# A change to a kernel

A Trainium2 kernel in raw Bass. Each change is traced through the code before it is run; then its result is given, and at the end why.

## The inputs

From the reference program:

~~~python
D_MODEL = 1024
BATCH = 1
SEQ = 1024
DEPTH = 1
DEC_BATCH = 1
DEC_SEQ = 32
PAST_LEN = 256
CHUNK = 64
N_META = 16
A_HEADS = 8
A_KV_HEADS = 2
A_GROUP = A_HEADS // A_KV_HEADS
A_HEAD_DIM = 64
A_Q = A_HEADS * A_HEAD_DIM
A_KV = A_KV_HEADS * A_HEAD_DIM
IDX_HEADS = 8
IDX_DIM = 64
IDX_Q = IDX_HEADS * IDX_DIM
TOPK_MAX = 256
Q_BLOCK = 128
B_HEADS = 4
B_KEY_DIM = 128
B_VAL_DIM = 128
B_KW = B_HEADS * B_KEY_DIM
B_WIDTH = B_HEADS * B_VAL_DIM
REC_BLOCK = 16
D_FF = 2816
ALPHA = (2.0 * DEPTH) ** 0.25
BETA = (8.0 * DEPTH) ** -0.25
LN_EPS = 1e-5
RMS_EPS = 1e-6
NEG_INF = -1e30
IN_SPLIT = (A_Q, A_KV, A_KV, IDX_Q, IDX_DIM, IDX_HEADS, B_KW, B_KW, B_WIDTH, B_WIDTH, D_MODEL, D_MODEL)
IN_TOTAL = A_Q + 2 * A_KV + IDX_Q + IDX_DIM + IDX_HEADS + 2 * B_KW + 2 * B_WIDTH + 2 * D_MODEL
kernel_name = 'hybrid_dsa_hgrn2_streaming_step'
_drawn_inputs = setup_inputs
def setup_inputs(seed: int = 0) -> dict:
    key = jax.random.key(seed)
    ks = iter(jax.random.split(key, 64))
    def nrm(shape, scale=1.0):
        return jax.random.normal(next(ks), shape, jnp.float32) * scale
    din = D_MODEL ** -0.5
    in_scales = (din, din, din * BETA, din, din, din, din, din, din * BETA, din, din, din)
    w_in = jnp.concatenate([nrm((DEPTH, D_MODEL, n), s) for n, s in zip(IN_SPLIT, in_scales)], axis=-1)
    return {
        'x_prompt': nrm((BATCH, SEQ, D_MODEL)),
        'x_sample': nrm((DEC_BATCH, DEC_SEQ, D_MODEL)),
        'cache_k': nrm((DEPTH, DEC_BATCH, PAST_LEN, A_KV_HEADS, A_HEAD_DIM)),
        'cache_v': nrm((DEPTH, DEC_BATCH, PAST_LEN, A_KV_HEADS, A_HEAD_DIM), BETA),
        'cache_kidx': nrm((DEPTH, DEC_BATCH, PAST_LEN, IDX_DIM)),
        'state_hgrn': nrm((DEPTH, DEC_BATCH, B_HEADS, B_KEY_DIM, B_VAL_DIM), 0.5),
        'meta': nrm((N_META, D_MODEL)),
        'ln1_g': 1.0 + nrm((DEPTH, D_MODEL), 0.02),
        'ln1_b': nrm((DEPTH, D_MODEL), 0.02),
        'ffn1_wg': nrm((DEPTH, D_MODEL, D_FF), din),
        'ffn1_wu': nrm((DEPTH, D_MODEL, D_FF), din),
        'ffn1_wd': nrm((DEPTH, D_FF, D_MODEL), (D_FF ** -0.5) * BETA),
        'w_in': w_in,
        'lb_param': nrm((DEPTH + 1, B_KW), 0.1),
        'g_norm': 1.0 + nrm((DEPTH, B_HEADS, B_VAL_DIM), 0.02),
        'w_a_proj': nrm((DEPTH, A_Q, D_MODEL), (A_Q ** -0.5) * BETA),
        'w_b_proj': nrm((DEPTH, B_WIDTH, D_MODEL), (B_WIDTH ** -0.5) * BETA),
        'w_out': nrm((DEPTH, D_MODEL, D_MODEL), din * BETA),
        'ln2_g': 1.0 + nrm((DEPTH, D_MODEL), 0.02),
        'ln2_b': nrm((DEPTH, D_MODEL), 0.02),
        'ffn2_wg': nrm((DEPTH, D_MODEL, D_FF), din),
        'ffn2_wu': nrm((DEPTH, D_MODEL, D_FF), din),
        'ffn2_wd': nrm((DEPTH, D_FF, D_MODEL), (D_FF ** -0.5) * BETA),
        'ln3_g': 1.0 + nrm((DEPTH, D_MODEL), 0.02),
        'ln3_b': nrm((DEPTH, D_MODEL), 0.02),
    }
def setup_inputs(seed=0):
    import zlib
    import numpy as np
    out = dict(_drawn_inputs(seed))
    spreads = {}
    factors = {'cache_k': 5.162,
     'cache_v': 3.524,
     'cache_kidx': 3.097,
     'state_hgrn': 3.796,
     'g_norm': 33.451,
     'ln2_g': 7.743,
     'ln2_b': 16.633,
     'ln3_g': 22.963,
     'ln3_b': 23.809}
    for name, (base, spread) in spreads.items():
        noise = np.random.default_rng([zlib.crc32(name.encode()), seed]).standard_normal(out[name].shape)
        drawn = base * np.exp(spread * noise) if base else spread * noise
        out[name] = __import__('jax').numpy.asarray(drawn.astype(out[name].dtype))
    for name, factor in factors.items():
        out[name] = (out[name] * factor).astype(out[name].dtype)
    return out
~~~

## The kernel

This version passes the check below. Parts that the changes do not touch are left out, as marked.

~~~python
from contextlib import ExitStack
import concourse.bass as bass
from concourse import mybir
F32 = mybir.dt.float32
F32R = mybir.dt.float32r
BF16 = mybir.dt.bfloat16
I32 = mybir.dt.int32
ALU = mybir.AluOpType
ACT = mybir.ActivationFunctionType
AX = mybir.AxisListType
P = 128
D = 1024
KD = D // P
N_META, SEQ, DEC, PAST = 16, 1024, 32, 256
LP = N_META + SEQ
T = LP + DEC
# ... lines 17 to 23 left out
HEADS, DH = 8, 64
QB = 128
NB = SEQ // QB
TOPK = 256
TOPK_S = (PAST + DEC) // 4
NS = PAST + DEC
BH, DK = 4, 128
RB = 80
NRB = LP // RB
# ... lines 33 to 47 left out
class Core:
    def __init__(self, nc):
        self.nc, self.sems = nc, []
    def sem(self, name):
        self.sems.append(self.nc.alloc_semaphore(name=name))
        return self.sems[-1]
# ... lines 54 to 57 left out
    def sb(self, stack, name, shape, dtype=F32):
        return stack.enter_context(self.nc.sbuf_tensor(name, shape, dtype))
    def ps(self, stack, name, shape):
        return stack.enter_context(self.nc.psum_tensor(name, shape, F32))
# ... lines 62 to 130 left out
        sb = lambda n, s: c.sb(st, f"{name}_{n}", s)
        self.gamma, self.beta, self.eps, self.ones = sb("gamma", [P, KD]), sb("beta", [P, KD]), sb("eps", [P, 1]), sb("ones", [P, P])
        self.sd, self.rstd = sb("sd", [P, 358]), sb("rstd", [P, 358])
        self.sq = sb("sq", [P, 2, 2, 358]) if scratch is None else scratch
# ... lines 135 to 216 left out
def ffn(c, dram, name, norm_name=None):
# ... lines 218 to 221 left out
    with ExitStack() as st:
        sb = lambda n, s, d=F32: c.sb(st, f"{name}_{n}", s, d)
        sem = lambda n: c.sem(f"{name}_{n}")
# ... lines 225 to 232 left out
        gate = sb("gate", [P, 2, 358])
# ... lines 234 to 411 left out
def last_norm(c, dram, name):
    nc = c.nc
    NT = len(TT)
    with ExitStack() as st:
        sb = lambda n, s, d=F32: c.sb(st, f"{name}_{n}", s, d)
        sem = lambda n: c.sem(f"{name}_{n}")
# ... lines 418 to 422 left out
        gb_in, eps_set, turned, stat, aggr, sqrt, recip, norm, scaled, shifted = (
# ... lines 424 to 493 left out
class QueryStack:
    def __init__(self, c, name, stack, pairs):
        self.stack, self.pairs = stack, pairs
        self.hi_done, self.lo_done, self.crossed = (c.sem(f"{name}_{n}") for n in ("qhi", "qlo", "qx"))
    def parts(self, n, tile):
        for i, head in enumerate(self.pairs[n]):
            here, there = (slice(0, DH), slice(DH, P)) if i == 0 else (slice(DH, P), slice(0, DH))
            for at, t0, w in QUERY_COLS:
                yield here, there, head, slice(at, at + w), tile[here, t0:t0 + w]
    def heads(self, act, n, tile):
        for here, _, head, cols, q in self.parts(n, tile):
            act.activation(self.stack[here, head, cols], q, ACT.Copy).then_inc(self.hi_done, 1)
    def rests(self, dve, n, tile):
        for i, (here, _, head, cols, q) in enumerate(self.parts(n, tile)):
            dve.wait_ge(self.hi_done, 4 * n + i + 1)
            dve.tensor_tensor(q, q, self.stack[here, head, cols].bitcast(F32), ALU.subtract).then_inc(self.lo_done, 1)
        for i, (_, there, head, cols, q) in enumerate(self.parts(n, tile)):
            dve.wait_ge(self.lo_done, 4 * n + i + 1)
            dve.tensor_copy(self.stack[there, head, cols], q).then_inc(self.crossed, 1)
def product_stacked(pe, out, queries, k_hi, k_lo):
    pe.matmul(out, queries, k_hi, start=True, stop=False)
    return pe.matmul(out, queries, k_lo, start=False, stop=True)
class Projection:
    def __init__(self, c, st, name, w, tiles, banks):
        self.c, self.w, self.tiles, self.banks = c, w.rearrange("(k p) m -> p k m", p=P), tiles, banks
        self.raw = c.sb(st, f"{name}_raw", [P, 2, KD, P])
        self.hi = c.sb(st, f"{name}_hi", [P, 2, KD, P], F32R)
        self.lo = c.sb(st, f"{name}_lo", [P, 2, KD, P], F32R)
        self.ps = [c.ps(st, f"{name}_ps{i}", [P, 512]) for i in range(banks)]
        self.loaded = [c.sem(f"{name}_loaded{i}") for i in range(2)]
        self.hi_done, self.lo_done, self.mm, self.drained = (
            c.sem(f"{name}_{n}") for n in ("hi_done", "lo_done", "mm", "drained"))
# ... lines 526 to 532 left out
    def split_hi(self, act, n):
# ... lines 534 to 536 left out
        act.activation(self.hi[:, n % 2], self.raw[:, n % 2], ACT.Copy).then_inc(self.hi_done, 1)
    def split_lo(self, pool, n):
        pool.wait_ge(self.hi_done, n + 1)
        pool.tensor_tensor(self.lo[:, n % 2], self.raw[:, n % 2], self.hi[:, n % 2].bitcast(F32),
                           ALU.subtract).then_inc(self.lo_done, 1)
# ... lines 542 to 551 left out
    def drain(self, act, n, i, outs, func=ACT.Copy, scale=1.0):
# ... lines 553 to 566 left out
SPILLED = [(col, j, func) for col, m, func in ((C_BI, 4, ACT.Copy), (C_BG, 4, ACT.Silu), (C_GA, 8, ACT.Sigmoid),
                                               (C_GB, 8, ACT.Sigmoid)) for j in range(m)]
SP_BI, SP_BG, SP_GA, SP_GB = 0, 4, 8, 16
def index_and_project(c, dram):
# ... lines 571 to 582 left out
    with ExitStack() as st:
        sb = lambda n, s, d=F32: c.sb(st, f"ix_{n}", s, d)
        sem = lambda n: c.sem(f"ix_{n}")
# ... lines 586 to 588 left out
        ks_t = sb("ks_t", [P, NS])
        ks_hi, ks_lo = sb("ks_hi", [P, NS], F32R), sb("ks_lo", [P, NS], F32R)
        k_hi, k_lo = c.k_hi, c.k_lo
        queries = QueryStack(c, "ix", c.q_stack, [(2 * j, 2 * j + 1) for j in range(4)])
        k_hi_done, k_lo_done, ks_hi_done, ks_lo_done = (sem(n) for n in ("khi", "klo", "kshi", "kslo"))
# ... lines 594 to 604 left out
        ps_s = [c.ps(st, f"ix_ps{i}", [P, 512]) for i in range(3)]
        ki_turned, ki_done, ki_out = sem("ki_turned"), sem("ki_done"), sem("ki_out")
        kidx_in, wi_turned, wi_done, kidx_mm, ks_done, k_crossed = (
            sem(n) for n in ("kidx_in", "wi_mm", "wi", "kidx_mm", "ks", "kx"))
        s_mm, relu_done, acc_done = sem("s_mm"), sem("relu"), sem("acc")
        qs_set, dist_set, d = sem("qs"), sem("dist"), sem("d")
        spilled = [sem(f"spilled{i}") for i in range(3)]
        norm = Norm(c, st, "ln1", ps_s, 4.0 * LN_EPS,
                    scratch[:, 0:4 * 358].rearrange("p (a b t) -> p a b t", a=2, b=2))
        h_out = [sem(f"h_out{i}") for i in range(3)]
# ... lines 615 to 622 left out
        blocks = [(n, b, QB) for n, b in enumerate(range(1, NB))] + [(NB - 1, "s", DEC)]
# ... lines 624 to 626 left out
        with nc.Block() as block:
# ... lines 628 to 647 left out
            def _(pool):
                norm.constants(pool)
                pool.iota(dist[:].bitcast(I32), [[-1, LP]], base=LP - P, channel_multiplier=1).then_inc(dist_set, 1)
# ... lines 651 to 659 left out
            def _(pe):
# ... lines 661 to 688 left out
                pe.wait_ge(queries.crossed, 16)
                pe.wait_ge(k_crossed, 2)
# ... lines 691 to 693 left out
                for n, (b, h, k0, w) in enumerate(units):
                    if n >= 3:
                        pe.wait_ge(relu_done, n - 2)
                    at, hi, lo = (0, ks_hi, ks_lo) if b == "s" else (DEC + QB * b, k_hi, k_lo)
                    product_stacked(pe, ps_s[n % 3][:, 0:w], c.q_stack[:, h, at:at + QB], hi[:, k0:k0 + w],
                                    lo[:, k0:k0 + w]).then_inc(s_mm, 1)
# ... lines 700 to 705 left out
            def _(act):
# ... lines 707 to 721 left out
                for n in range(NI):
# ... lines 723 to 729 left out
                    else:
                        act.activation(k_hi[0:DH], ik, ACT.Copy).then_inc(k_hi_done, 1)
                def drain(n, i):
# ... lines 733 to 735 left out
                    elif m < 8:
                        pr.drain(act, n, i, c.aq[:, m - 4, :], scale=qscale[:, m - 4:m - 3])
                    elif m < 10:
                        pr.drain(act, n, i, c.ak if m == 8 else c.av)
# ... lines 740 to 746 left out
                act.wait_ge(queries.crossed, 16)
                for n, (b, h, k0, w) in enumerate(units):
                    m = DEC if b == "s" else QB
                    act.wait_ge(s_mm, n + 1)
                    if n >= 3:
                        act.wait_ge(acc_done, n - 2)
                    act.activation(relu[0:m, n % 3, 0:w], ps_s[n % 3][0:m, 0:w], ACT.Relu).then_inc(relu_done, 1)
# ... lines 754 to 756 left out
                for n in range(NI + EARLY // 3, NTL):
# ... lines 758 to 764 left out
                    if m >= 0:
                        pr.wait_drained(act, n)
                        act.dma_start(c.spill[m], c.y[:, 5 + m % 3, :]).then_inc(spilled[m % 3], 16)
# ... lines 768 to 770 left out
            def _(dve):
# ... lines 772 to 780 left out
                dve.tensor_copy(ks_t[:, 0:PAST], ps_misc[:, P:3 * P]).then_inc(ks_done, 1)
                pr.wait_drained(dve, NI - 1)
                dve.tensor_copy(ks_t[0:DH, PAST:NS], ik[:, LP:T]).then_inc(ks_done, 1)
                dve.tensor_copy(ks_t[DH:P, PAST:NS], ik[:, LP:T]).then_inc(ks_done, 1)
                dve.wait_ge(k_hi_done, 1)
                dve.tensor_tensor(k_lo[0:DH], ik, k_hi[0:DH].bitcast(F32), ALU.subtract).then_inc(k_lo_done, 1)
                dve.tensor_copy(k_hi[DH:P], k_hi[0:DH]).then_inc(k_crossed, 1)
                dve.wait_ge(k_lo_done, 1)
                dve.tensor_copy(k_lo[DH:P], k_lo[0:DH]).then_inc(k_crossed, 1)
                dve.wait_ge(ks_done, 3)
                dve.tensor_copy(ks_hi[:], ks_t[:]).then_inc(ks_hi_done, 1)
                dve.wait_ge(ks_hi_done, 1)
                dve.tensor_tensor(ks_lo[:], ks_t[:], ks_hi[:].bitcast(F32), ALU.subtract).then_inc(ks_lo_done, 1)
# ... lines 794 to 796 left out
                dve.tensor_scalar(wi[:, 1:NB, :], turned[:, 0:NB - 1, 0:HEADS], scale, None, ALU.mult).then_inc(wi_done, 1)
                dve.tensor_scalar(wi[0:DEC, NB, :], turned[0:DEC, NB - 1, 0:HEADS], scale, None, ALU.mult).then_inc(wi_done, 1)
                dve.wait_ge(ki_turned, 1)
                for t, (t0, n) in enumerate(TT):
                    bank = pr.ps[3] if t < 8 else ps_misc
                    dve.tensor_copy(ki_tok[0:n, t, :], bank[0:n, t % 8 * DH:(t % 8 + 1) * DH]).then_inc(ki_done, 1)
                dve.wait_ge(wi_done, 2)
                for n, (b, h, k0, w) in enumerate(units):
# ... lines 805 to 810 left out
                    else:
                        dve.wait_ge(acc_done, index[(b, h - 1, k0)] + 1)
# ... lines 813 to 860 left out
                with dve.Fori(0, 31) as r:
# ... lines 862 to 873 left out
                    dve.wait_ge(d, r * per + (at + 1 + len(blocks)))
                    dve.tensor_scalar(take[:], cnt[:], TOPK - 0.5, bit_f[:, 0:1], ALU.is_ge, ALU.mult).then_inc(d, 1)
                    dve.wait_ge(d, r * per + (at + 2 + len(blocks)))
# ... lines 877 to 888 left out
                for n, b, rows in blocks:
# ... lines 890 to 892 left out
                    z0 = LP - P - PAST if b == "s" else LP - P - N_META - QB * b
# ... lines 894 to 900 left out
                    step(dve.scalar_tensor_tensor(out=r_, in0=s, scalar=thr[0:rows, n:n + 1], in1=r_,
                                                  op0=ALU.is_lt, op1=ALU.add))
                    settled()
                    step(dve.scalar_tensor_tensor(out=s, in0=r_, scalar=FAR, in1=dist[0:rows, z0:z0 + keys],
                                                  op0=ALU.mult, op1=ALU.add))
                    settled()
# ... lines 907 to 916 stand in the diff
            att.append(("V", n - 1))
            if (n - 1) % HEADS == 1 and n > HEADS:
                att.append(("X", (n - 1) // HEADS - 1))
    att.append(("X", att_blocks - 1))
    rec = [("g", h) for h in range(BH)] + [("e", q) for q in range(2 * 4 * BH)] + [("G", 0)]
# ... lines 922 to 924 left out
    rec += [("n", h) for h in range(BH)]
    out, done = [], 0
    for i, part in enumerate(att):
        out.append(part)
        share = (i + 1) / len(att) * 1.12
        while done < len(rec) and (done + 1) / len(rec) <= share:
            out.append(rec[done])
            done += 1
    return out + rec[done:]
def mixers(c, dram):
    nc = c.nc
    NT = len(TT)
    blocks = []
# ... lines 938 to 947 left out
    order = pass_order(len(blocks), NRT)
    piece_at, turn_at = {}, {}
    n_piece = n_turn = 0
    for what, n in order:
        if what == "S":
            piece_at[n] = n_piece
            n_piece += len(pieces(blocks[units[n][0]][2]))
        elif what == "T":
            tiles = (blocks[units[n][0]][2] + P - 1) // P
            turn_at["T", n] = n_turn
            n_turn += (tiles + 3) // 4
        elif what == "X":
            turn_at["X", n] = n_turn
            n_turn += 1
    fx, vals, rq = c.y[:, 0:4, :], c.y[:, 4:8, :], c.rq
    def token_span(m):
        return (m * RB, RB) if m < NRB else (LP, DEC)
    with ExitStack() as st:
        sb = lambda n, s, d=F32: c.sb(st, f"mx_{n}", s, d)
        sem = lambda n: c.sem(f"mx_{n}")
# ... lines 968 to 973 stand in the diff
        total, inv = sb("total", [P, 2, HEADS]), sb("inv", [P, HEADS])
        o_tok = sb("o_tok", [P, HEADS * DH])
        ps_s = [c.ps(st, f"mx_s{i}", [P, 512]) for i in range(2)]
        ps_t = [c.ps(st, f"mx_t{i}", [P, 512]) for i in range(2)]
        ps_o = c.ps(st, "mx_o", [P, 512])
        cache_in, kv_out = sem("cache"), sem("kv_out")
# ... lines 980 to 991 stand in the diff
        causal = sb("causal", [RB, BH, RB])
        state = sb("state", [P, 2, BH * DK])
        grown_state, sample_state = sb("gstate", [P, BH * DK]), sb("sstate", [P, BH * DK])
        ps_kv, ps_ao, ps_u = (c.ps(st, f"mx_r{n}", [P, 512]) for n in ("kv", "ao", "u"))
        ps_n = (ps_ao, ps_kv, ps_u)
        vals_in, gate_in, lb_in, st_in, st_out, cst = (sem(n) for n in ("vals", "gate", "lb", "st_in", "st_out", "cst"))
        diff_done, sig_done, ln_done, rest_done, d, scanned, grown, scaled, g_done = (
            sem(n) for n in ("diff", "sig", "ln", "rest", "d", "scan", "grown", "scaled", "g"))
        turned, ktok_done, vtok_done, att_mm, att_done, out_mm, out_done, st_mm, sum_done, st_done = (
            sem(n) for n in ("rturn", "rk", "rv", "amm", "att", "omm", "out", "smm", "sum", "state"))
        sq_done, r_mm, rms_done, rinv_done, on_done, gated, bounded = (
            sem(n) for n in ("sq", "r_mm", "rms", "rinv", "on", "gated", "bounded"))
        quarters = [(h, q * (T // 4)) for h in range(BH) for q in range(4)]
        NQ = len(quarters)
        prep = []
        for src, dst in ((c.ak, k_tok), (c.av, v_tok)):
            prep += [(src[:, t0:t0 + n], dst[0:n, t, :], n) for t, (t0, n) in enumerate(TT)]
        prep += [(c.av[:, LP:T], cv_tok[0:DEC, 2, :], DEC)]
        prep += [(ck_tok[:, n, :], ks_t[:, n * P:(n + 1) * P], P) for n in range(2)]
        def per_block(t):
            return t[:, 0:LP].rearrange("p (n t) -> p n t", t=RB)
        def by_head(t):
            return t.rearrange("p (h x) -> p h x", h=BH)
        with nc.Block() as block:
            @block.sync
            def _(sp):
                for r in range(2):
                    sp.dma_start(lbp[:, r, :], dram["lb_param"][r].rearrange("(h k) -> k h", k=DK),
                                 allow_slow_non_contiguous=True).then_inc(lb_in, 16)
                sp.dma_start(ck_tok[:], dram["cache_k"].rearrange("(n p) m -> p n m", p=P)).then_inc(cache_in, 16)
# ... lines 1022 to 1032 stand in the diff
                sp.dma_start(dram["new_state_s"].rearrange("h k v -> k h v"), by_head(state[:, NRT % 2])).then_inc(st_out, 16)
                sp.wait_ge(st_out, 32)
                sp.wait_ge(kv_out, n_out)
            @block.gpsimd
            def _(pool):
                pool.memset(keep[:], 1.0).then_inc(cst, 1)
# ... lines 1039 to 1043 left out
                pool.memset(keep[:, LP:LP + 1], 0.0).then_inc(cst, 1)
                pool.affine_select(out=causal[:], in_=causal[:], compare_op=ALU.is_ge, fill=0.0, base=0,
                                   pattern=[[0, BH], [1, RB]], channel_multiplier=-1).then_inc(cst, 1)
                def square(h):
                    for i, (t0, w) in enumerate(CHUNKS):
                        if h >= 1:
                            pool.wait_ge(r_mm, 3 * h + i - 2)
                        pool.tensor_tensor(sq[:, i, 0:w], rq[:, h, t0:t0 + w], rq[:, h, t0:t0 + w], ALU.mult).then_inc(sq_done, 1)
                pool.wait_ge(out_done, NRT)
                pool.wait_ge(gate_in, 32)
                square(0)
                for h in range(BH):
                    if h + 1 < BH:
                        square(h + 1)
                    for i, (t0, w) in enumerate(CHUNKS):
                        out = rq[:, h, t0:t0 + w]
                        pool.wait_ge(on_done, 3 * h + i + 1)
                        pool.tensor_tensor(out, out, gate[:, h, t0:t0 + w], ALU.mult).then_inc(gated, 1)
            @block.tensor
            def _(pe):
                pe.wait_ge(cache_in, 32)
                for m, (src, dst, rows) in enumerate(prep):
                    if m >= 2:
# ... lines 1067 to 1083 stand in the diff
                    pe.wait_ge(exp_done, n + 1)
                    tiles = (keys + P - 1) // P
                    for j, k in enumerate(range(0, tiles, 4)):
                        x = turn_at["T", n] + j
                        if x >= 2:
                            pe.wait_ge(t_done, x - 1)
                        for i in range(k, min(k + 4, tiles)):
                            r = min(P, keys - i * P)
                            mm = pe.transpose(ps_t[x % 2][0:r, (i - k) * QB:(i - k) * QB + m],
                                              prob[0:m, n % (LOOK + 1), i * P:i * P + r], c.ident[0:m, 0:m])
                        mm.then_inc(t_mm, 1)
                def values(n):
                    b, h = units[n]
                    q0, m, keys, prompt, _ = blocks[b]
# ... lines 1098 to 1100 left out
                    vt = v_tok if prompt else cv_tok
                    kv = slice(DH * (h // 4), DH * (h // 4) + DH)
# ... lines 1103 to 1117 left out
                for what, n in order:
# ... lines 1119 to 1126 left out
                    elif what in "kv":
                        t0, w = token_span(n)
                        if what == "k":
                            pe.wait_ge(scaled, 2 * NQ)
# ... lines 1131 to 1155 left out
                    elif what == "o":
# ... lines 1157 to 1160 left out
                        src = state[:, n % 2] if n < NRB else sample_state
                        for h in range(BH):
                            head = slice(h * DK, (h + 1) * DK)
                            out = ps_ao[:, h * w:(h + 1) * w]
                            pe.matmul(out, src[:, head], rq[:, h, t0:t0 + w], start=True, stop=False)
                            mm = pe.matmul(out, rv_tok[0:w, n % 2, head], att[0:w, n % 2, h * w:(h + 1) * w],
                                           start=False, stop=True)
                        mm.then_inc(out_mm, 1)
                    elif what == "n":
# ... lines 1170 to 1172 left out
                            pe.wait_ge(sum_done, NRT)
                        for i, (t0, w) in enumerate(CHUNKS):
                            pe.wait_ge(sq_done, 3 * n + i + 1)
                            if n >= 1:
                                pe.wait_ge(rms_done, 3 * n + i - 2)
# ... lines 1178 to 1183 stand in the diff
                    act.activation(kk[:, h, :], fx[:, h, :], ACT.Sigmoid, scale=-1.0).then_inc(sig_done, 1)
                act.wait_ge(sig_done, 1 + BH)
                for h in range(BH):
                    act.activation(fx[:, h, :], fx[:, h, :], ACT.Sigmoid).then_inc(sig_done, 1)
                act.wait_ge(sig_done, 1 + 2 * BH)
                act.wait_ge(rest_done, 1)
                for h in range(BH):
                    act.activation(fx[:, h, :], fx[:, h, :], ACT.Ln, scale=rest[:, h:h + 1],
                                   bias=lb[:, h:h + 1]).then_inc(ln_done, 1)
                def softmax(n):
                    b, h = units[n]
                    m, keys = blocks[b][1], blocks[b][2]
# ... lines 1196 to 1198 left out
                    act.activation(prob[0:m, n % (LOOK + 1), 0:keys], prob[0:m, n % (LOOK + 1), 0:keys], ACT.Exp, bias=bias[0:m, n % 2:n % 2 + 1],
                                   scale=2.0 ** -(h + 1), accum_out=total[0:m, b % 2, h:h + 1]).then_inc(exp_done, 1)
                def keep_turned(n):
                    b, h = units[n]
                    m, keys = blocks[b][1], blocks[b][2]
                    tiles = (keys + P - 1) // P
                    for j, k in enumerate(range(0, tiles, 4)):
# ... lines 1206 to 1210 left out
                        full = min(cnt, keys // P - k)
                        if full:
                            ins = act.activation(prob_t[:, n % 2, k:k + full, 0:m],
                                                 ps_t[x % 2][:, 0:full * QB].rearrange("p (k q) -> p k q", q=QB)[:, :, 0:m], ACT.Copy)
                        if full < cnt:
                            r = keys - (k + full) * P
# ... lines 1217 to 1223 stand in the diff
                    elif what == "X":
                        q0, m = blocks[n][0:2]
                        x = turn_at["X", n]
                        act.wait_ge(t_mm, x + 1)
                        act.activation(c.aq[:, :, q0:q0 + m], ps_t[x % 2][:].rearrange("p (j q) -> p j q", j=4)[:, :, 0:m],
                                       ACT.Copy).then_inc(t_done, 1)
                    elif what == "e":
                        h, t0 = quarters[n % NQ]
                        act.wait_ge(scanned, h + 1)
                        if n >= 2:
                            act.wait_ge(scaled, n - 1)
                        act.activation(grow[:, n % 2, :], fx[:, h, t0:t0 + T // 4], ACT.Exp,
                                       scale=1.0 if n < NQ else -1.0).then_inc(grown, 1)
                    elif what == "G":
                        act.wait_ge(g_done, 1)
                        act.activation(g[:], g[:], ACT.Exp).then_inc(g_done, 1)
                    elif what in "kv":
                        t0, w = token_span(n)
                        act.wait_ge(turned, 2 * n + (1 if what == "k" else 2))
# ... lines 1243 to 1245 left out
                        dst, done = (rk_tok, ktok_done) if what == "k" else (rv_tok, vtok_done)
                        act.activation(dst[0:w, n % 2, :], ps_kv[0:w, :], ACT.Copy).then_inc(done, 1)
                    elif what == "n":
                        for i, (t0, w) in enumerate(CHUNKS):
# ... lines 1250 to 1252 left out
                            act.activation(rms[:, i, 0:w], ps_n[i][:, 0:w], ACT.Sqrt, bias=eps[:]).then_inc(rms_done, 1)
            @block.vector
            def _(dve):
                dve.wait_ge(lb_in, 32)
                dve.tensor_tensor(lbp[:, 2, :], lbp[:, 0, :], lbp[:, 1, :], ALU.subtract).then_inc(diff_done, 1)
                for m, (src, dst, rows) in enumerate(prep):
# ... lines 1259 to 1264 stand in the diff
                dve.wait_ge(cst, 7)
                def sums(h):
                    base = 7 * h
                    dve.wait_ge(sig_done, 2 + h)
                    dve.tensor_scalar(kk[:, h, :], kk[:, h, :], rest[:, h:h + 1], None, ALU.mult).then_inc(d, 1)
                    dve.wait_ge(ln_done, h + 1)
                    dve.tensor_tensor_scan(fx[:, h, :], keep[:], fx[:, h, :], 0.0, ALU.mult, ALU.add).then_inc(d, 1)
                    dve.wait_ge(d, base + 2)
                    rows = per_block(fx[:, h, :])
                    for out, a, b in ((b_mid, RB // 2, LP + DEC // 2), (b_end, RB - 1, T - 1)):
                        dve.tensor_copy(out[:, h, 0:NRB], rows[:, :, a]).then_inc(d, 1)
                        dve.tensor_copy(out[:, h, NRB:NRT], fx[:, h, b:b + 1]).then_inc(d, 1)
                    dve.wait_ge(d, base + 6)
                    dve.tensor_scalar(fx[:, h, LP:T], fx[:, h, LP:T], b_mid[:, h, NRB:NRT], None, ALU.subtract).then_inc(d, 1)
                    dve.wait_ge(d, base + 7)
                    dve.tensor_tensor(rows, rows, b_mid[:, h, 0:NRB].unsqueeze(2).broadcast_to([P, NRB, RB]),
                                      ALU.subtract).then_inc(scanned, 1)
                    if h == BH - 1:
                        base = 7 * BH
                        dve.tensor_tensor(g[:, :, 0:NRT], b_end[:], b_mid[:], ALU.subtract).then_inc(d, 1)
# ... lines 1285 to 1289 left out
                def peaks(n):
                    b, h = units[n]
                    q0, m, keys, _, far = blocks[b]
                    parts = pieces(keys)
                    if n > LOOK:
                        dve.wait_ge(t_mm, turn_at["T", n - LOOK - 1] + ((keys_tiles(n - LOOK - 1) + 3) // 4))
                    if n >= 2:
                        dve.wait_ge(bias_done, n - 1)
                    for i, (k0, w) in enumerate(parts):
                        x = piece_at[n] + i
                        dve.wait_ge(s_mm, x + 1)
                        dve.tensor_tensor_reduce(prob[0:m, n % (LOOK + 1), k0:k0 + w], ps_s[x % 2][0:m, 0:w], far[:, k0:k0 + w], 1.0,
                                                 -3.0e38, ALU.subtract, ALU.max, peak[0:m, n % 2, i:i + 1]).then_inc(peak_done, 1)
                    dve.wait_ge(peak_done, piece_at[n] + len(parts))
# ... lines 1304 to 1307 left out
                def keys_tiles(n):
                    return (blocks[units[n][0]][2] + P - 1) // P
                def outputs(b):
                    q0, m = blocks[b][0:2]
                    dve.wait_ge(o_mm, (b + 1) * HEADS)
                    if b >= 1:
                        dve.wait_ge(otok_done, b)
                    dve.reciprocal(inv[0:m, :], total[0:m, b % 2, :]).then_inc(inv_done, 1)
                    dve.wait_ge(inv_done, b + 1)
                    if b >= 1:
                        dve.wait_ge(t_mm, turn_at["X", b - 1] + 1)
                    dve.tensor_tensor(o_tok[0:m, :].rearrange("p (h d) -> p h d", h=HEADS),
# ... lines 1320 to 1326 stand in the diff
                    elif what == "g":
                        sums(n)
                    elif what == "e":
                        h, t0 = quarters[n % NQ]
                        dve.wait_ge(grown, n + 1)
                        dst = (rq if n < NQ else kk)[:, h, t0:t0 + T // 4]
                        dve.tensor_tensor(dst, dst, grow[:, n % 2, :], ALU.mult).then_inc(scaled, 1)
                    elif what == "G":
                        dve.wait_ge(g_done, 2)
                        dve.wait_ge(st_in, 16)
                        dve.tensor_tensor(by_head(sample_state[:]), by_head(sample_state[:]),
                                          g[:, :, NRT:NRT + 1].broadcast_to([P, BH, DK]), ALU.mult).then_inc(st_done, 1)
                    elif what == "a":
# ... lines 1340 to 1343 left out
                        dst = att[0:w, n % 2, 0:BH * w]
                        dve.tensor_scalar(dst, ps_ao[0:w, 0:BH * w], 1e30, -1e30, ALU.min, ALU.max).then_inc(bounded, 1)
                        dve.wait_ge(bounded, n + 1)
                        dve.tensor_tensor(dst.rearrange("p (h t) -> p h t", h=BH), dst.rearrange("p (h t) -> p h t", h=BH),
                                          causal[0:w, :, 0:w], ALU.mult).then_inc(att_done, 1)
                    elif what == "u":
# ... lines 1350 to 1356 left out
                        dve.tensor_tensor(by_head(state[:, 1 - n % 2]), by_head(grown_state[:]),
                                          g[:, :, n:n + 1].broadcast_to([P, BH, DK]), ALU.mult).then_inc(st_done, 1)
                    elif what == "o":
                        t0, w = token_span(n)
                        dve.wait_ge(out_mm, n + 1)
                        dve.tensor_copy(rq[:, :, t0:t0 + w], by_head(ps_ao[:, 0:BH * w])).then_inc(out_done, 1)
                    elif what == "n":
                        dve.wait_ge(gate_in, 32)
                        for i, (t0, w) in enumerate(CHUNKS):
                            out = rq[:, n, t0:t0 + w]
                            dve.wait_ge(rms_done, 3 * n + i + 1)
                            dve.reciprocal(rms[:, i, 0:w], rms[:, i, 0:w]).then_inc(rinv_done, 1)
# ... lines 1369 to 1371 left out
def mixer_output(c, dram):
# ... lines 1373 to 1376 left out
    with ExitStack() as st:
        sb = lambda n, s, d=F32: c.sb(st, f"mo_{n}", s, d)
        sem = lambda n: c.sem(f"mo_{n}")
# ... lines 1380 to 1388 left out
        up_in, dn_in, sig_in = (sem(n) for n in ("up_in", "dn_in", "sig_in"))
        y_in = sem("y_in")
        x_hi_done, x_lo_done, up_hi_done, up_lo_done, dn_hi_done, dn_lo_done = (
            sem(n) for n in ("xhi", "xlo", "uphi", "uplo", "dnhi", "dnlo"))
        up_mm, mul_done, sum_done, mhi_done, mix_done, dn_mm, y_done = (
            sem(n) for n in ("up_mm", "mul", "sum", "mhi", "mix", "dn_mm", "y"))
        with nc.Block() as block:
            @block.sync
            def _(sp):
                for t in range(KD):
                    if t >= 1:
                        sp.wait_ge(up_lo_done, t)
                    for src, at in ((wa, 0), (wb, 4)):
                        sp.dma_start(up_raw[:, at:at + 4, :], src[:, :, t * P:(t + 1) * P]).then_inc(up_in, 16)
# ... lines 1403 to 1407 left out
                    sp.dma_start(sig[:, 0, :], c.spill[SP_GA + t]).then_inc(sig_in, 16)
                    sp.dma_start(sig[:, 1, :], c.spill[SP_GB + t]).then_inc(sig_in, 16)
# ... lines 1410 to 1412 left out
            def _(act):
                def split_up(t):
# ... lines 1415 to 1417 left out
                    act.activation(up_hi[:, t % 2], up_raw[:], ACT.Copy).then_inc(up_hi_done, 1)
                def split_down(t):
# ... lines 1420 to 1422 left out
                    act.activation(dn_hi[:, t % 2], dn_raw[:], ACT.Copy).then_inc(dn_hi_done, 1)
                for n, (t0, w) in enumerate(CHUNKS):
                    for g in range(2):
                        act.activation(x_hi[:, g, :, t0:t0 + w], outs[g][:, :, t0:t0 + w], ACT.Copy).then_inc(x_hi_done, 1)
# ... lines 1427 to 1436 left out
            def _(pool):
                def rest_up(t):
                    pool.wait_ge(up_hi_done, t + 1)
                    pool.tensor_tensor(up_lo[:, t % 2], up_raw[:], up_hi[:, t % 2].bitcast(F32),
                                       ALU.subtract).then_inc(up_lo_done, 1)
                def rest_down(t):
                    pool.wait_ge(dn_hi_done, t + 1)
                    pool.tensor_tensor(dn_lo[:, t % 2], dn_raw[:], dn_hi[:, t % 2].bitcast(F32),
                                       ALU.subtract).then_inc(dn_lo_done, 1)
# ... lines 1446 to 1482 left out
            def _(dve):
                def mix(t, n):
# ... lines 1485 to 1500 left out
                    dve.tensor_tensor(mix_lo[:, t % 2, t0:t0 + w], pa[:, 0:w], mix_hi[:, t % 2, t0:t0 + w].bitcast(F32),
                                      ALU.subtract).then_inc(mix_done, 1)
                for n, (t0, w) in enumerate(CHUNKS):
                    for g in range(2):
                        dve.wait_ge(x_hi_done, 2 * n + g + 1)
                        dve.tensor_tensor(x_lo[:, g, :, t0:t0 + w], outs[g][:, :, t0:t0 + w],
                                          x_hi[:, g, :, t0:t0 + w].bitcast(F32), ALU.subtract).then_inc(x_lo_done, 1)
# ... lines 1508 to 1524 left out
def build(nc, dram):
    c = Core(nc)
    c.spill = nc.dram_tensor("spill", (len(SPILLED), P, T), F32, kind="Internal").ap()
# ... lines 1528 to 1543 left out
            c.k_hi, c.k_lo = c.sb(early, "k_hi", [P, T], F32R), c.sb(early, "k_lo", [P, T], F32R)
        with ExitStack() as mixer:
            c.aq = c.sb(mixer, "aq", [P, 4, T])
            c.rq = c.sb(mixer, "rq", [P, 4, T])
            with ExitStack() as inner:
                c.ak, c.av = c.sb(inner, "ak", [P, T]), c.sb(inner, "av", [P, T])
# ... lines 1550 to 1587 left out
~~~

## The check

Each version is built for the chip and then run in the instruction-level simulator with its race detector on. The run must end, and the outputs must be finite and agree with the reference within bounds. A version can fail by a data race, a semaphore race, a deadlock, NaN or inf, wrong values, a read of memory that it has not written, or a refusal by the build. The simulator fills memory that was never written with NaN and refuses most reads of bytes that still belong to an earlier tile.

## Change 1, to the kernel above

~~~diff
--- before.py
+++ after.py
@@ -907,10 +907,12 @@
 LOOK = 2
 def pass_order(att_blocks, n_rec):
     units = att_blocks * HEADS
-    att = [("S", n) for n in range(LOOK)]
+    att = [("Q", 0)] + [("S", n) for n in range(LOOK)]
     for n in range(units + 1):
         if n + LOOK < units:
             att.append(("S", n + LOOK))
+            if (n + LOOK) % HEADS == 3 and (n + LOOK) // HEADS + 1 < att_blocks:
+                att.append(("Q", (n + LOOK) // HEADS + 1))
         if n < units:
             att.append(("T", n))
         if n >= 1:
@@ -968,6 +970,12 @@
         k_tok, v_tok = sb("k_tok", [P, NT, P]), sb("v_tok", [P, NT, P])
         ck_tok, cv_tok = sb("ck_tok", [P, 2, P]), sb("cv_tok", [P, 3, P])
         ks_t = sb("ks_t", [P, NS])
+        stack = sb("stack", [P, 2, HEADS, QB], F32R)
+        k_hi, k_lo = sb("k_hi", [P, 2, LP], F32R), sb("k_lo", [P, 2, LP], F32R)
+        ks_hi, ks_lo = sb("ks_hi", [P, 2, NS], F32R), sb("ks_lo", [P, 2, NS], F32R)
+        halves = (slice(0, DH), slice(DH, P))
+        qhi_done, qlo_done, crossed, khi_done, klo_done, k_crossed = (
+            sem(n) for n in ("qhi", "qlo", "qx", "khi", "klo", "kx"))
         prob = sb("prob", [P, LOOK + 1, LP])
         prob_t = sb("prob_t", [P, 2, NT, QB])
         peak, peak_s, bias = sb("peak", [P, 2, 3]), sb("peak_s", [P, 2, 3]), sb("bias", [P, 2])
@@ -980,12 +988,13 @@
         kv_mm, kv_done, s_mm, peak_done, bias_done, exp_done, t_mm, t_done, o_mm, inv_done, otok_done = (
             sem(n) for n in ("kv_mm", "kv", "s_mm", "peak", "bias", "exp", "t_mm", "t", "o_mm", "inv", "otok"))
         kk = sb("kk", [P, BH, T])
-        gate = sb("gate", [P, BH, T])
+        gate = fx
         lbp, lb, rest = sb("lbp", [P, 3, BH]), sb("lb", [P, BH]), sb("rest", [P, BH])
         gn, eps, ones = sb("gn", [P, BH]), sb("eps", [P, 1]), sb("ones", [P, P])
         keep = sb("keep", [P, T], BF16)
         grow = sb("grow", [P, 2, T // 4])
-        sq, rms = sb("sq", [P, 3, 358]), sb("rms", [P, 3, 358])
+        sq, rms = (c.y[:, k:k + 2, :].rearrange("p a t -> p (a t)")[:, 0:3 * 358].rearrange("p (n t) -> p n t", n=3)
+                   for k in (4, 6))
         b_mid, b_end, g = sb("bmid", [P, BH, NRT]), sb("bend", [P, BH, NRT]), sb("g", [P, BH, NRT + 1])
         rk_tok, rv_tok = sb("rk_tok", [RB, 2, BH * DK]), sb("rv_tok", [RB, 2, BH * DK])
         att = sb("att", [RB, 2, BH * RB])
@@ -1022,11 +1031,12 @@
                 sp.dma_start(cv_tok[:, 0:2, :], dram["cache_v"].rearrange("(n p) m -> p n m", p=P)).then_inc(cache_in, 16)
                 sp.dma_start(by_head(sample_state[:]), dram["state_hgrn"].rearrange("h k v -> k h v")).then_inc(st_in, 16)
                 sp.dma_start(vals, c.spill[SP_BI:SP_BI + 4].rearrange("n p t -> p n t")).then_inc(vals_in, 16)
-                sp.dma_start(gate[:], c.spill[SP_BG:SP_BG + 4].rearrange("n p t -> p n t")).then_inc(gate_in, 16)
                 sp.dma_start(gn[:], dram["g_norm"].rearrange("h v -> v h"), allow_slow_non_contiguous=True).then_inc(gate_in, 16)
                 sp.wait_ge(kv_done, len(prep))
                 n_out = store_rows(sp, k_tok, dram["new_k_p"], dram["new_k_s"], kv_out)
                 n_out += store_rows(sp, v_tok, dram["new_v_p"], dram["new_v_s"], kv_out)
+                sp.wait_ge(scaled, 2 * NQ)
+                sp.dma_start(gate, c.spill[SP_BG:SP_BG + 4].rearrange("n p t -> p n t")).then_inc(gate_in, 16)
                 sp.wait_ge(st_done, NRB + 1)
                 sp.dma_start(dram["new_state_p"].rearrange("h k v -> k h v"), by_head(state[:, NRB % 2])).then_inc(st_out, 16)
                 sp.wait_ge(st_done, NRT + 1)
@@ -1067,17 +1077,21 @@
                         pe.wait_ge(kv_done, m - 1)
                     pe.transpose(ps_t[m % 2][0:rows, 0:P], src, c.ident[:]).then_inc(kv_mm, 1)
                 pe.wait_ge(kv_done, len(prep) + 1)
+                pe.wait_ge(k_crossed, 4)
                 def scores(n):
                     b, h = units[n]
                     q0, m, keys, prompt, _ = blocks[b]
-                    half = slice(DH * (h // 4), DH * (h // 4) + DH)
-                    kt = c.ak if prompt else ks_t
+                    hi, lo = (k_hi, k_lo) if prompt else (ks_hi, ks_lo)
+                    if h == 0:
+                        pe.wait_ge(crossed, 2 * b + 2)
+                        if not prompt:
+                            pe.wait_ge(k_crossed, 8)
                     for i, (k0, w) in enumerate(pieces(keys)):
                         x = piece_at[n] + i
                         if x >= 2:
                             pe.wait_ge(peak_done, x - 1)
-                        pe.matmul(ps_s[x % 2][0:m, 0:w], c.aq[half, h % 4, q0:q0 + m], kt[half, k0:k0 + w],
-                                  start=True, stop=True).then_inc(s_mm, 1)
+                        product_stacked(pe, ps_s[x % 2][:, 0:w], stack[:, b % 2, h, :], hi[:, h // 4, k0:k0 + w],
+                                        lo[:, h // 4, k0:k0 + w]).then_inc(s_mm, 1)
                 def turn(n):
                     b, h = units[n]
                     m, keys = blocks[b][1], blocks[b][2]
@@ -1178,6 +1192,16 @@
                             pe.matmul(ps_n[i][:, 0:w], ones[:], sq[:, i, 0:w], start=True, stop=True).then_inc(r_mm, 1)
             @block.scalar
             def _(act):
+                def make_stack(b):
+                    q0, m = blocks[b][0:2]
+                    if b >= 2:
+                        act.wait_ge(s_mm, piece_at[HEADS * (b - 1)])
+                    for g_ in range(2):
+                        act.activation(stack[halves[g_], b % 2, 4 * g_:4 * g_ + 4, 0:m], c.aq[halves[g_], :, q0:q0 + m],
+                                       ACT.Copy).then_inc(qhi_done, 1)
+                for g_ in range(2):
+                    act.activation(k_hi[halves[g_], g_, :], c.ak[halves[g_], 0:LP], ACT.Copy).then_inc(khi_done, 1)
+                make_stack(0)
                 act.wait_ge(diff_done, 1)
                 act.activation(lb[:], lbp[:, 2, :], ACT.Sigmoid).then_inc(sig_done, 1)
                 for h in range(BH):
@@ -1217,7 +1241,13 @@
                             ins = act.activation(prob_t[0:r, n % 2, k + full, 0:m], ps_t[x % 2][0:r, full * QB:full * QB + m], ACT.Copy)
                         ins.then_inc(t_done, 1)
                 for what, n in order:
-                    if what == "S":
+                    if what == "Q" and n >= 1:
+                        make_stack(n)
+                        if n == 1:
+                            act.wait_ge(kv_done, len(prep) + 1)
+                            for g_ in range(2):
+                                act.activation(ks_hi[halves[g_], g_, :], ks_t[halves[g_], :], ACT.Copy).then_inc(khi_done, 1)
+                    elif what == "S":
                         softmax(n)
                     elif what == "T":
                         keep_turned(n)
@@ -1259,6 +1289,27 @@
                     dve.wait_ge(kv_mm, m + 1)
                     dve.tensor_copy(dst, ps_t[m % 2][0:rows, 0:P]).then_inc(kv_done, 1)
                 dve.tensor_copy(ks_t[:, PAST:NS], c.ak[:, LP:T]).then_inc(kv_done, 1)
+                def stack_rests(b):
+                    q0, m = blocks[b][0:2]
+                    for g_ in range(2):
+                        q = c.aq[halves[g_], :, q0:q0 + m]
+                        dve.wait_ge(qhi_done, 2 * b + g_ + 1)
+                        dve.tensor_tensor(q, q, stack[halves[g_], b % 2, 4 * g_:4 * g_ + 4, 0:m].bitcast(F32),
+                                          ALU.subtract).then_inc(qlo_done, 1)
+                    for g_ in range(2):
+                        dve.wait_ge(qlo_done, 2 * b + g_ + 1)
+                        dve.tensor_copy(stack[halves[1 - g_], b % 2, 4 * g_:4 * g_ + 4, 0:m],
+                                        c.aq[halves[g_], :, q0:q0 + m]).then_inc(crossed, 1)
+                def key_rests(x, src, hi, lo):
+                    for g_ in range(2):
+                        here, there = halves[g_], halves[1 - g_]
+                        dve.wait_ge(khi_done, 2 * x + g_ + 1)
+                        dve.tensor_tensor(lo[here, g_, :], src[here], hi[here, g_, :].bitcast(F32), ALU.subtract).then_inc(klo_done, 1)
+                        dve.tensor_copy(hi[there, g_, :], hi[here, g_, :]).then_inc(k_crossed, 1)
+                        dve.wait_ge(klo_done, 2 * x + g_ + 1)
+                        dve.tensor_copy(lo[there, g_, :], lo[here, g_, :]).then_inc(k_crossed, 1)
+                stack_rests(0)
+                key_rests(0, c.ak[:, 0:LP], k_hi, k_lo)
                 dve.wait_ge(sig_done, 1)
                 dve.tensor_scalar(rest[:], lb[:], -1.0, 1.0, ALU.mult, ALU.add).then_inc(rest_done, 1)
                 dve.wait_ge(rest_done, 1)
@@ -1320,7 +1371,12 @@
                                       ps_o[0:m, :].rearrange("p (h d) -> p h d", h=HEADS),
                                       inv[0:m, :].unsqueeze(2).broadcast_to([m, HEADS, DH]), ALU.mult).then_inc(otok_done, 1)
                 for what, n in order:
-                    if what == "S":
+                    if what == "Q" and n >= 1:
+                        stack_rests(n)
+                        if n == 2:
+                            dve.wait_ge(kv_done, len(prep) + 1)
+                            key_rests(1, ks_t[:], ks_hi, ks_lo)
+                    elif what == "S":
                         peaks(n)
                     elif what == "V" and n % HEADS == HEADS - 1:
                         outputs(n // HEADS)
~~~

### Trace

1. Hunks in order.
- `pass_order`: adds ("Q", 0) at the front, and ("Q", b+1) after S of unit 8b+3.
- Buffers: `stack` [P,2,8,128], `k_hi`/`k_lo` [P,2,1040], `ks_hi`/`ks_lo` [P,2,288], all F32R; six semaphores.
- `gate` becomes `fx` (c.y 0:4). `sq`, `rms` become views of c.y 4:6 and 6:8, under `vals`.
- SP: the gate DMA moves behind `scaled` >= 2*NQ.
- PE: waits for `k_crossed` and `crossed`; `scores` uses two stacked matmuls over all 128 output rows.
- ACT: `make_stack`, the key heads, Q cases. DVE: `stack_rests`, `key_rests`, Q cases.

2. Does the stacked product equal q·k? For g_=0, `stack[0:64, ., 0:4]` holds rounded q and `stack[64:128, ., 0:4]` gets the rest. For g_=1 the halves swap. `k_hi[:, g, :]` has the same rounded key in both halves, because `hi[there]` copies `hi[here]`; likewise `k_lo`. The contraction over 128 rows gives (q_hi+q_lo)·k_hi plus (q_hi+q_lo)·k_lo. Head h used `c.aq[half h//4, h%4]`, which is stack index 4*(h//4)+h%4, key group h//4. The mapping agrees, and the product is closer than plain F32R would be.

3. Key semaphores. At the start ACT raises `khi_done` to 2. DVE with x=0 waits 1, then 2. Each g_ raises `klo_done` once and `k_crossed` twice, so `k_crossed` is 4 after x=0, exactly PE's first wait. With x=1: `khi_done` 3 and 4, `klo_done` 3 and 4, `k_crossed` 8. The copy `hi[there]` reads ACT's half, covered by the `khi_done` wait. The copy of `lo` waits on `klo_done`, as it must: the Trainium skill's Vector engine page says that the DRAIN does not make a same-engine read-after-write safe.

4. `ks_t`: ACT at Q1 waits `kv_done` >= len(prep)+1, which includes the last `dve.tensor_copy(ks_t[:, PAST:NS]...)`. DVE waits on the same count at Q2. The increments are all DVE's, so this total means that every copy finished. ACT reaches Q1 ahead of DVE's Q2 in the same order list.

5. Query semaphores, b=0: `qhi_done` 1, 2; `qlo_done` 1, 2; `crossed` 2. PE waits 2*0+2. For b=1 it waits 4; for b=8 it waits 18. Each block adds two to each, so the numbers hold. The in-place subtract on `c.aq` follows ACT's read by `qhi_done`; the crossing copy follows the subtract by `qlo_done`.

6. Can ACT overwrite a slot still in use? At b=2 it waits `s_mm` >= piece_at[8], the number of pieces of units 0 to 7, all of block 0. The increment rides on the second matmul of `product_stacked`, and PE matmuls complete in program order, so slot 0's matmuls are finished. DVE's reads and copies of that slot precede `crossed`, on which PE waited before those matmuls. At b=8 piece_at[56] covers block 6. The write is ordered.

7. Is there a cycle? Q b+1 stands after S of unit 8b+3, five units before S of unit 8b+8. ACT at Q2 follows S 11 and needs only units 0 to 7. DVE at Q2 needs ACT's Q2, whose inputs are earlier entries. PE's scores of unit 16 need DVE's Q2, earlier still. At the start, DVE finishes prep with PE before PE stops at `k_crossed` 4; ACT makes k_hi and stack 0 without waiting on either. For the sample, `k_crossed` 8 comes from Q2, so its block must stand at index 2 or later. The block list is left out; the analogous printed index list puts "s" last.

8. Q entries elsewhere: "Q" in "kv" is false, and ("Q", 0) matches no printed branch on ACT or DVE. PE's branches at 1119–1126 are not shown. `piece_at` and `turn_at` ignore Q.

9. Does PE read unwritten stack columns? `scores` always loads `stack[:, b % 2, h, :]`, 128 columns, while `make_stack` writes 0:m. With m=32 for a sample at index 8, slot 0 was fully written by block 6 if m=128 there; columns 32:128 are old but finite, and DVE reads only `ps_s[x % 2][0:m, 0:w]`. If the first block had m=16 for the meta rows, columns 16:128 would be unwritten and the read would fail. The block-building lines are left out. The index pass makes prompt blocks of QB rows only, plus DEC, with `z0 = LP - P - N_META - QB * b`, which points to queries starting at N_META. This stays the chief open point.

10. `gate` over `fx`. Who still reads `fx` when the DMA lands? ACT reads it in "e"; DVE waits `grown` n+1 and then increments `scaled`, so `scaled` = 32 follows all 32 Exp reads. The scans, copies and subtracts of `sums` precede `scanned`, which each "e" awaits. So the DMA is behind every printed reader and writer. `gate_in` still totals 32 from two DMAs, and Pool and DVE wait for 32, both complete. SP's later `st_done` waits do not feed `scaled`, so no cycle forms.

11. `sq` and `rms` over `vals`. Two rows of T=1072 give 2144 elements; 3*358=1074 fits. Pool's first `square` follows `pool.wait_ge(out_done, NRT)`. Each "o" step uses `rv_tok`, which comes from the "v" transposes of `vals`, so all of those finished. ACT writes `rms` after `r_mm`, itself after `sq_done`. The views 4:6 and 6:8 are disjoint from each other and from gate in 0:4.

12. `c.aq` and X: X of block b overwrites q columns after its V matmuls, which follow that block's scores and `crossed`. Later blocks' queries are other columns.

13. Operand legality: F32R stationary and moving operands have 128 rows; w <= 512 stays inside one bank. Both SBUF inputs of each subtract start in the same quadrant (both at 0 or both at 64). DVE's half-crossing copies have one input. PE alone writes `ps_s`, and the `peak_done` wait per piece is kept; the ACT work added touches no PSUM.

14. Space: added 8192+16640+4608=29440 bytes per partition; removed 17152+8592=25744. Growth is 3696 bytes. The full total depends on tensors left out and cannot be formed.

15. Weighing: no printed line gives a race, wrong count or cycle. The riskiest new access is the full-width stack read, closed for a final 32-row block by the earlier 128-column writes of the same slot. The riskiest overlay, gate on `fx`, is closed by `sp.wait_ge(scaled, 2 * NQ)`. Remaining doubt lies in the hidden block list and the unsummed space. The forecast is a pass.

Verdict before the run: it passes the check (chance of passing: 74 in 100).

### Result

The version passed the check.

## Why change 1 passed

A near version deadlocked:

~~~text
DeadlockException: Deadlock detected!
simulate(): machine quiescent with 24 timeline(s) still parked — deadlock:
  core 0 I-10201: parked on SemWait { wait: SyncWait { sync_type: semaphore, id: 128, ant_name: Some("mx_rest"), wait_mode: sem_ge_imm, wait_value: Some(1), wait_reg: None }, receive_overhead_ns: 8 }
  core 0 I-11160: parked on SemWait { wait: SyncWait { sync_type: semaphore, id: 103, ant_name: Some("mx_khi"), wait_mode: sem_ge_imm, wait_value: Some(3), wait_reg: None }, receive_overhead_ns: 7 }
[cut]
~~~

From that version to this one:

~~~diff
--- before.py
+++ after.py
@@ -1078,5 +1078,5 @@
                     pe.transpose(ps_t[m % 2][0:rows, 0:P], src, c.ident[:]).then_inc(kv_mm, 1)
                 pe.wait_ge(kv_done, len(prep) + 1)
-                pe.wait_ge(k_crossed, 8)
+                pe.wait_ge(k_crossed, 4)
                 def scores(n):
                     b, h = units[n]
@@ -1085,4 +1085,6 @@
                     if h == 0:
                         pe.wait_ge(crossed, 2 * b + 2)
+                        if not prompt:
+                            pe.wait_ge(k_crossed, 8)
                     for i, (k0, w) in enumerate(pieces(keys)):
                         x = piece_at[n] + i
@@ -1239,10 +1241,11 @@
                             ins = act.activation(prob_t[0:r, n % 2, k + full, 0:m], ps_t[x % 2][0:r, full * QB:full * QB + m], ACT.Copy)
                         ins.then_inc(t_done, 1)
-                act.wait_ge(kv_done, len(prep) + 1)
-                for g_ in range(2):
-                    act.activation(ks_hi[halves[g_], g_, :], ks_t[halves[g_], :], ACT.Copy).then_inc(khi_done, 1)
                 for what, n in order:
                     if what == "Q" and n >= 1:
                         make_stack(n)
+                        if n == 1:
+                            act.wait_ge(kv_done, len(prep) + 1)
+                            for g_ in range(2):
+                                act.activation(ks_hi[halves[g_], g_, :], ks_t[halves[g_], :], ACT.Copy).then_inc(khi_done, 1)
                     elif what == "S":
                         softmax(n)
@@ -1298,8 +1301,5 @@
                         dve.tensor_copy(stack[halves[1 - g_], b % 2, 4 * g_:4 * g_ + 4, 0:m],
                                         c.aq[halves[g_], :, q0:q0 + m]).then_inc(crossed, 1)
-                stack_rests(0)
-                for x, (src, hi, lo) in enumerate(((c.ak[:, 0:LP], k_hi, k_lo), (ks_t[:], ks_hi, ks_lo))):
-                    if x == 1:
-                        dve.wait_ge(kv_done, len(prep) + 1)
+                def key_rests(x, src, hi, lo):
                     for g_ in range(2):
                         here, there = halves[g_], halves[1 - g_]
@@ -1309,4 +1309,6 @@
                         dve.wait_ge(klo_done, 2 * x + g_ + 1)
                         dve.tensor_copy(lo[there, g_, :], lo[here, g_, :]).then_inc(k_crossed, 1)
+                stack_rests(0)
+                key_rests(0, c.ak[:, 0:LP], k_hi, k_lo)
                 dve.wait_ge(sig_done, 1)
                 dve.tensor_scalar(rest[:], lb[:], -1.0, 1.0, ALU.mult, ALU.add).then_inc(rest_done, 1)
@@ -1372,4 +1374,7 @@
                     if what == "Q" and n >= 1:
                         stack_rests(n)
+                        if n == 2:
+                            dve.wait_ge(kv_done, len(prep) + 1)
+                            key_rests(1, ks_t[:], ks_hi, ks_lo)
                     elif what == "S":
                         peaks(n)
~~~

The near version broke by a cycle between Activation and Vector over the sample's stacked keys. In the near version, Vector ran both key sets before `dve.tensor_scalar(rest[:], ...).then_inc(rest_done, 1)`. For `x == 1` it waited for `khi_done` 3. Activation gave that increment only just before its order loop, after `act.wait_ge(rest_done, 1)` and the Ln pass.

The message shows both ends: one instruction parked on `mx_rest` >= 1, another on `mx_khi` >= 3. It names no engine, but the code does: Vector, stopped at `khi_done`, has not reached its own `rest_done` wait, so the first is Activation's.

This version calls only `key_rests(0, ...)` before `rest`. That call needs `khi_done` 1 and 2, which Activation issues before any wait on Vector. The sample heads move to Activation's Q1 and their rests to Vector's Q2.

The Tensor wait had to be split too. `pe.wait_ge(k_crossed, 4)` covers the prompt keys, and 8 is asked only under `if not prompt`. Asking 8 before all scores would stop Vector's `peaks`, which needs `s_mm`, ahead of Q2 (not run).

The rule comes from the code: each engine meets its waits in program order, so no wait may need an increment standing behind it in the cycle.

On a chip. No chip run of this version is shown, and a pass in the simulator leaves that open.

The trace in hindsight. The forecast was right. Steps 3 and 7 decided it: `khi_done` 1 and 2 precede every Activation wait, and `k_crossed` 8 comes from Q2. They do not name `rest_done`, the other end of the near version's cycle. The sums recount: 29440 added, 25744 removed, growth 3696 bytes.

Step 11's "ACT writes `rms` after `r_mm`" rests on left-out lines, as do its unprinted "o" waits. The nine-block, sample-last order in steps 5, 6, 7 and 9 is an inference.

The pass settles, for the simulator, that space suffices, that no unwritten `stack` column was read, that unseen Tensor branches tolerate "Q", and that the sample block's position causes no deadlock.

To carry over. When split or preparation work is added at the head of two engines' streams, list each engine's waits in program order and check that no awaited count stands behind a producer's wait that itself needs an increment standing after the awaiting wait; split a combined count where consumers need only part of it.
